# A change to a kernel

A Trainium2 kernel in raw Bass. Each change is traced through the code before it is run; then its result is given, and at the end why.

## The inputs

From the reference program:

~~~python
D_MODEL = 1024
BATCH = 1
SEQ = 512
DEPTH = 2
GRID_W = 64
CTX_LEN = 256
N_MIXERS = 2
N_CONV_LAYERS = (DEPTH + 1) // 2
N_ATTN_LAYERS = DEPTH // 2
CONV_WIDTH = 31
HEAD_DIM = 64
N_HEADS = D_MODEL // HEAD_DIM
N_KV_HEADS = N_HEADS // 4
GQA_GROUP = N_HEADS // N_KV_HEADS
QKV_DIM = (N_HEADS + 2 * N_KV_HEADS) * HEAD_DIM
WINDOW = 128
BLOCK = 128
ROPE_BASE = 10000.0
D_FF = 2816
FFN_CONV_WIDTH = 3
EPS = 1e-6
NEG = -1e30
DEPTH_2 = 1
MEM_LEN = 256
RMS_EPS = 1e-6
F_GROUPS = 8
F_GROUP_DIM = 64
F_WIDTH = F_GROUPS * F_GROUP_DIM
MLA_HEADS = 8
QK_NOPE_DIM = 64
QK_ROPE_DIM = 32
V_HEAD_DIM = 64
Q_LORA_RANK = 384
KV_LORA_RANK = 256
ROPE_THETA = 10000.0
Q_BLOCK = 128
MLA_OUT = MLA_HEADS * V_HEAD_DIM
MIX_WIDTH = F_WIDTH + MLA_OUT
IN_WIDTH = F_WIDTH + Q_LORA_RANK + KV_LORA_RANK + QK_ROPE_DIM
IN_SPLITS = (F_WIDTH, F_WIDTH + Q_LORA_RANK, F_WIDTH + Q_LORA_RANK + KV_LORA_RANK)
MEM_HEADS = 4
MEM_HEAD_DIM = D_MODEL // MEM_HEADS
N_EXPERTS = 16
CAPACITY_FACTOR = 2
def setup_inputs(seed=0):
    out = dict(first_inputs(seed))
    for name, value in second_inputs(seed + 1).items():
        if name != "x":
            out[name + "_2"] = value
    return out
def setup_inputs(seed=0):
    import zlib
    import numpy as np
    out = dict(_drawn_inputs(seed))
    spreads = {}
    factors = {'norm1_g': 3.033,
     'conv_b_pw1': 7.6,
     'conv_b_dw': 4.733,
     'conv_ln_g': 2.764,
     'conv_ln_b': 7.015,
     'conv_b_pw2': 5.133,
     'attn_sink': 64.0,
     'ffn_b_dw': 3.63,
     'g_mix_2': 4.56,
     'g_q_lat_2': 8.0,
     'g_kv_lat_2': 8.0,
     'g_mem_q_2': 8.0,
     'g_mem_kv_2': 8.0,
     'g_ffn_2': 4.058,
     'g_final_2': 8.017}
    for name, (base, spread) in spreads.items():
        noise = np.random.default_rng([zlib.crc32(name.encode()), seed]).standard_normal(out[name].shape)
        drawn = base * np.exp(spread * noise) if base else spread * noise
        out[name] = jnp.asarray(drawn.astype(out[name].dtype))
    for name, factor in factors.items():
        out[name] = (out[name] * factor).astype(out[name].dtype)
    return out
~~~

## The kernel

This version passes the check below. Parts that the changes do not touch are left out, as marked.

~~~python
import math
from contextlib import contextmanager
import numpy as np
import concourse.bass as bass
from concourse import mybir
F32 = mybir.dt.float32
F32R = mybir.dt.float32r
I32 = mybir.dt.int32
ACT = mybir.ActivationFunctionType
ALU = mybir.AluOpType
AX = mybir.AxisListType
P = 128
D = 1024
KD = D // P
# ... lines 15 to 30 left out
RAWS, SPLITS = 4, 2
# ... lines 32 to 36 left out
for _name, _n in (("norm1_0", 16), ("norm2_0", 16), ("norm1_1", 16), ("norm2_1", 16), ("ada_b0", 96), ("ada_b1", 96),
                  ("b_pw1", 16), ("w_dw", 8 * CONV_TAPS), ("b_dw", 8), ("ln_g", 8), ("ln_b", 8), ("b_pw2", 8),
                  ("ffn0", 44 * 4), ("ffn1", 44 * 4), ("sink", HEADS), ("g_mix", 16), ("g_mem", 16), ("g_ffn", 16),
                  ("g_q", 3), ("g_kv", 2), ("cond", 16), ("final_1", 8), ("freq", 1), ("slot", 1), ("final_2", 8)):
# ... lines 41 to 59 left out
class Program:
    def __init__(self, nc, dram):
# ... lines 62 to 65 left out
        self.raw_landed = [nc_sem(f"raw_landed{i}") for i in range(RAWS)]
# ... lines 67 to 70 left out
        self.expert_landed = [nc_sem(f"expert_landed{i}") for i in range(RAWS)]
# ... lines 72 to 82 left out
        self.RAW = self.at("RAW", [P, RAWS, SLOT], F32, at)
        at += RAWS * SLOT * 4
# ... lines 85 to 99 left out
        self.PS = nc.alloc_psum_tensor("PS", [P, 4, 1024], F32)
# ... lines 101 to 126 left out
    def prm(self, name, index=0, n=1):
        a = PARAMS[name][0]
        return self.PRM[:, bass.ds(a + index, n)]
# ... lines 130 to 140 left out
def f32(ap):
    return ap.bitcast(F32)
# ... lines 143 to 153 left out
def ahead(g, i, s, by):
    if isinstance(i, int) and 4 * i + s + by >= g.n:
# ... lines 156 to 159 left out
def load_ahead(prog, sp, g, i, s):
    to, u = ahead(g, i, s, RAWS)
    if to is None:
        return
    slot = (g.base + s) % RAWS
    sp.wait_ge(prog.weights_lo, g.base + 4 * i + s + 1)
    sp.dma_start(prog.RAW[:, slot, 0:to.length], to.src[u]).then_inc(prog.raw_landed[slot], 16)
def split_hi_ahead(prog, act, g, i, s):
    to, _ = ahead(g, i, s, SPLITS)
# ... lines 169 to 171 left out
    act.wait_ge(prog.raw_landed[at % RAWS], 16 * (i + at // RAWS + 1))
    act.wait_ge(prog.unit_done, g.base + 4 * i + s + 1)
    act.activation(prog.WHI[:, at % SPLITS, 0:to.length], prog.RAW[:, at % RAWS, 0:to.length],
                   ACT.Copy).then_inc(prog.weights_hi, 1)
def split_lo_ahead(prog, dve, g, i, s):
    to, _ = ahead(g, i, s, SPLITS)
# ... lines 178 to 182 left out
    dve.tensor_tensor(prog.WLO[:, at % SPLITS, 0:to.length], prog.RAW[:, at % RAWS, 0:to.length],
                      f32(prog.WHI[:, at % SPLITS, 0:to.length]), ALU.subtract).then_inc(prog.weights_lo, 1)
def multiply(prog, pe, g, i, s, xh, xl, segments, psum_free):
    slot = (g.base + s) % SPLITS
    pe.wait_ge(prog.weights_lo, g.base + 4 * i + s + 1)
    pe.wait_ge(psum_free, 4 * i + s + 1)
    last = None
    for k in range(g.k):
        wh = prog.WHI[:, slot, k * P:(k + 1) * P]
        wl = prog.WLO[:, slot, k * P:(k + 1) * P]
# ... lines 193 to 197 left out
def multiply_all(prog, pe, g, xh, xl, segments, psum_free, before, wait=lambda i, s: None):
# ... lines 199 to 208 left out
    for k in range(g.k):
        pe.wait_ge(before.lo, k + 1)
        for s in range(2):
            slot = (g.base + s) % SPLITS
            wh, wl = (w[:, slot, k * P:(k + 1) * P] for w in (prog.WHI, prog.WLO))
# ... lines 214 to 245 left out
class Ada:
# ... lines 247 to 261 left out
    def multiply(self, pe):
        prog, PS = self.prog, self.prog.PS
        pe.nop().then_inc(self.kept, 2)
# ... lines 265 to 280 left out
    def keep(self, act):
        act.nop().then_inc(self.turned, 2)
# ... lines 283 to 304 left out
def condition(prog, first):
    with prog.block("ada") as block:
# ... lines 307 to 309 left out
        def _(sp):
            ada.load(sp)
            sp.dma_start(prog.X[:], prog.dram["xT"]).then_inc(prog.raw_landed_x, 16)
            for u in range(RAWS):
                sp.dma_start(prog.RAW[:, u, 0:first.length], first.src[u]).then_inc(prog.raw_landed[u], 16)
# ... lines 315 to 319 left out
        def _(act):
            ada.keep(act)
            for u in range(SPLITS):
                act.wait_ge(prog.raw_landed[u], 16)
                act.activation(prog.WHI[:, u, 0:first.length], prog.RAW[:, u, 0:first.length],
                               ACT.Copy).then_inc(prog.weights_hi, 1)
        @block.vector
        def _(dve):
            ada.finish(dve, [(0, 0, 2)], [(0, 0)]).wait()
            for u in range(SPLITS):
                dve.wait_ge(prog.weights_hi, u + 1)
                dve.tensor_tensor(prog.WLO[:, u, 0:first.length], prog.RAW[:, u, 0:first.length],
                                  f32(prog.WHI[:, u, 0:first.length]), ALU.subtract).then_inc(prog.weights_lo, 1)
class Norm:
    def __init__(self, prog, gain, shift, segments):
# ... lines 335 to 343 left out
        self.rstd_done, self.normed, self.full = prog.sem("rstd"), prog.sem("normed"), prog.sem("full")
        self.hi, self.lo = prog.sem("hi"), prog.sem("lo")
    def on_scalar(self, act):
# ... lines 347 to 352 left out
        for k in range(KD):
# ... lines 354 to 359 left out
            ins.then_inc(self.full, 1)
            act.wait_ge(self.full, k + 1)
# ... lines 362 to 368 left out
    def on_vector(self, dve):
# ... lines 370 to 372 left out
        for k in range(KD + 1):
            if k < KD:
                if k >= 2:
                    dve.wait_ge(self.full, k - 1)
# ... lines 377 to 393 left out
def gated_projection(prog, g, before):
    with prog.block("pw1") as block:
        before = before()
# ... lines 397 to 420 left out
        def _(dve):
            dve.nop().then_inc(gated, 2)
# ... lines 423 to 450 left out
        def _(pe):
# ... lines 452 to 455 left out
            pe.nop().then_inc(psum_free, g.n)
# ... lines 457 to 494 left out
class LayerNormSilu:
    def __init__(self, prog):
# ... lines 497 to 499 left out
        self.full = reg.take("FULL", [P, 2, TOK])
# ... lines 501 to 505 left out
        self.normed, self.act_full = prog.sem("normed"), prog.sem("full")
        self.hi, self.lo = prog.sem("hi"), prog.sem("lo")
    def on_scalar(self, act):
# ... lines 509 to 517 left out
        for k in range(KD):
# ... lines 519 to 521 left out
            act.activation(self.full[:, k % 2, :], self.tmp[:, k % 2, :], ACT.Silu, bias=self.prog.prm("ln_b", k),
                           scale=self.prog.prm("ln_g", k)).then_inc(self.act_full, 1)
            act.wait_ge(self.act_full, k + 1)
            act.activation(self.prog.XNH[:, k, :], self.full[:, k % 2, :], ACT.Copy).then_inc(self.hi, 1)
# ... lines 526 to 535 left out
    def on_vector(self, dve):
# ... lines 537 to 544 left out
        for k in range(KD + 1):
# ... lines 546 to 551 left out
            if k >= 1:
                dve.wait_ge(self.hi, k)
                dve.tensor_tensor(self.prog.XNL[:, k - 1, :], self.full[:, (k - 1) % 2, :], f32(self.prog.XNH[:, k - 1, :]),
                                  ALU.subtract).then_inc(self.lo, 1)
def project(prog, g, xh, xl, segments, gate=None, bias=None, before=None):
    with prog.block(g.name) as block:
        before = before and before()
# ... lines 559 to 601 left out
        def _(pe):
            if before is not None:
                before.on_tensor(pe)
            pe.nop().then_inc(psum_free, 4)
            multiply_all(prog, pe, g, xh, xl, lambda u: segments, psum_free, before)
def ffn_up(prog, g, layer, group, segments, before=None):
    tok = segments[-1][1]
    with prog.block("up") as block:
        before = before and before()
# ... lines 611 to 640 left out
        def _(dve):
            dve.nop().then_inc(y_free, 2)
            dve.nop().then_inc(psum_free, 4)
# ... lines 644 to 670 left out
def collect(prog, g, segments_of, dest_of, loads=(), before=None):
    with prog.block(g.name) as block:
        before = before and before()
# ... lines 674 to 698 left out
        def _(pe):
            if before is not None:
                before.on_tensor(pe)
            pe.nop().then_inc(psum_free, 4)
            multiply_all(prog, pe, g, prog.XNH, prog.XNL, segments_of, psum_free, before)
def window_qkv(prog, g, before):
# ... lines 705 to 712 left out
    def kind(u):
        return u if isinstance(u, int) and u >= KD else 0
# ... lines 715 to 719 left out
def window_rope(prog):
    with prog.block("rope") as block:
        reg = prog.region(prog.attn.at_, prog.top)
        part = reg.take("PART", [P, 2, LAT])
# ... lines 724 to 762 left out
def window_attention(prog):
    with prog.block("attn") as block:
# ... lines 765 to 773 left out
        PS = prog.PS
# ... lines 775 to 799 left out
        def _(pe):
            pe.nop().then_inc(attended, 2)
            pe.nop().then_inc(exped, 2)
            pe.nop().then_inc(copied, 1)
            pe.nop().then_inc(out_free, 1)
            pe.nop().then_inc(turned, 2)
# ... lines 806 to 951 left out
EXPERTS, CAPACITY = 16, 64
# ... lines 953 to 976 left out
        PS = prog.PS
# ... lines 978 to 1018 left out
def latents(prog):
    with prog.block("latents") as block:
# ... lines 1021 to 1028 left out
        U, PS = prog.UT, prog.PS
        squared, summed, root, done = prog.sem("squared"), prog.sem("summed"), prog.sem("root"), prog.sem("done")
# ... lines 1031 to 1052 left out
        def _(dve):
            step = Steps(dve, done)
# ... lines 1055 to 1080 left out
def latent_attention(prog):
    with prog.block("mla") as block:
# ... lines 1083 to 1095 left out
        U, PS = prog.UT, prog.PS
# ... lines 1097 to 1103 left out
        def two(slot):
            return PS[r, slot, :].rearrange("p (h t) -> p h t", h=2)
# ... lines 1106 to 1119 left out
        def _(pe):
            pe.nop().then_inc(exped, 2)
            pe.nop().then_inc(copied, 1)
            pe.nop().then_inc(out_free, 1)
            pe.nop().then_inc(turned, 2)
# ... lines 1125 to 1178 left out
        def _(dve):
            steps = Steps(dve, step, 2 * UNITS)
            dve.nop().then_inc(roped, 1)
# ... lines 1182 to 1237 left out
def memory_attention(prog):
    with prog.block("mem") as block:
# ... lines 1240 to 1246 left out
        PS = prog.PS
# ... lines 1248 to 1259 left out
        def _(pe):
            pe.nop().then_inc(attended, 1)
            pe.nop().then_inc(exped, 2)
            pe.nop().then_inc(copied, 1)
            pe.nop().then_inc(out_free, 1)
            pe.nop().then_inc(turned, 2)
# ... lines 1266 to 1362 left out
class Moe:
    def __init__(self, prog):
# ... lines 1365 to 1367 left out
        self.RAW = prog.at("RAWM", [P, RAWS, HALF_K * 512], F32, at)
        at += RAWS * HALF_K * 512 * 4
# ... lines 1370 to 1375 left out
def router(prog):
    moe = prog.moe = Moe(prog)
    with prog.block("router") as block:
# ... lines 1379 to 1396 left out
        PS, E = prog.PS, slice(0, EXPERTS)
        halves = [(x, t, h) for t in range(NT) for x in range(2) for h in range(2)]
        @block.sync
        def _(sp):
            sp.dma_start(R[:], prog.dram["router"]).then_inc(loaded, 16)
            sp.dma_start(prog.IOTA[:], prog.dram["iota"]).then_inc(loaded, 16)
            for j in range(RAWS):
                sp.dma_start(moe.RAW[:, j, :], prog.dram["experts"][j]).then_inc(prog.expert_landed[j], 16)
# ... lines 1405 to 1466 left out
            then(dve.tensor_tensor(L[:], pl, wide(stats[:, 0, :]), ALU.subtract))
            dve.wait_ge(exped, 1)
            then(dve.reduce_sum(stats[:, 0, :], L[:], AX.X))
            then(dve.reciprocal(stats[:, 1, :], stats[:, 0, :]))
            dve.tensor_tensor(L[:], L[:], wide(stats[:, 1, :]), ALU.mult).then_inc(probs, 1)
            dve.wait_ge(rows_kept, 1)
            then(dve.tensor_copy(WORK[E, :], ROW[E, 1, :]))
            for _ in range(CAPACITY // 8):
                then(dve.max(TOP[E, :], WORK[E, :]))
                then(dve.match_replace(WORK[E, :], TOP[E, :], WORK[E, :], -1.0))
            then(dve.tensor_scalar(SEL[E, :], WORK[E, :], 0.0, None, ALU.is_lt))
            then(dve.tensor_tensor_scan(RANK[E, :], SEL[E, :], ZERO[E, :], 0.0, ALU.add, ALU.add))
            dve.tensor_tensor(ROW[E, 0, :], RANK[E, :], SEL[E, :], ALU.mult).then_inc(slots, 1)
def gather(prog):
    moe = prog.moe
    with prog.block("gather") as block:
        NT = LAT // P
        hot, gathered = prog.sem("hot"), prog.sem("gathered")
        kept = [prog.sem("kept_by_act"), prog.sem("kept_by_dve")]
        work = [(k, x) for k in range(KD) for x in range(2)]
        @block.vector
        def _(dve):
            for t in range(NT):
                dve.tensor_tensor(moe.S[:, t, :].rearrange("p (e s) -> p e s", s=CAPACITY),
                                  prog.IOTA[:].unsqueeze(1).to_broadcast([P, EXPERTS, CAPACITY]),
                                  prog.SLOT_T[:, t, :].unsqueeze(2).to_broadcast([P, EXPERTS, CAPACITY]),
                                  ALU.is_equal).then_inc(hot, 1)
            for n, (k, x) in enumerate(work):
                if n % 2 == 1:
                    dve.wait_ge(gathered, n + 1)
                    dve.tensor_copy(moe.XS[:, :, k, x * 64:(x + 1) * 64],
                                    prog.PS[:, n % 4, :].rearrange("p (e s) -> p e s", s=CAPACITY)).then_inc(kept[1], 1)
        @block.scalar
        def _(act):
            for n, (k, x) in enumerate(work):
                if n % 2 == 0:
                    act.wait_ge(gathered, n + 1)
                    act.activation(moe.XS[:, :, k, x * 64:(x + 1) * 64],
                                   prog.PS[:, n % 4, :].rearrange("p (e s) -> p e s", s=CAPACITY), ACT.Copy).then_inc(kept[0], 1)
        @block.tensor
        def _(pe):
            for n, (k, x) in enumerate(work):
                if n >= 4:
                    pe.wait_ge(kept[n % 2], n // 2 - 1)
                src = (prog.HTH, prog.HTL)[x]
                for t in range(NT):
                    if n == 0:
                        pe.wait_ge(hot, t + 1)
                    for half in range(2):
                        last = pe.matmul(prog.PS[:, n % 4, half * 512:(half + 1) * 512], src[:, t, k * P:(k + 1) * P],
                                         moe.S[:, t, half * 512:(half + 1) * 512], start=(t == 0), stop=(t == NT - 1))
                last.then_inc(gathered, 1)
def experts(prog):
    moe = prog.moe
    with prog.block("moe") as block:
        reg = prog.region(moe.scratch, prog.top)
        ROWS = reg.take("ROWS", [P, 2, LAT])
        XU, XG = reg.take("XU", [P, KD, P], F32R), reg.take("XG", [P, KD, P], F32R)
        HT = reg.take("HT", [P, KD, P], F32R)
        HS = reg.take("HS", [P, KD, CAPACITY])
        SIL = reg.take("SIL", [P, KD, CAPACITY])
        A, B = reg.take("A", [P, D]), reg.take("B", [P, D])
        YH, YL = reg.take("YH", [P, D], F32R), reg.take("YL", [P, D], F32R)
        ST = reg.take("ST", [P, LAT], F32R)
        prod = reg.take("PROD", [P, LAT])
        gate = reg.take("GATE", [P, 2])
        SUM2 = reg.take("SUM2", [P, P])
        RAW, WHI, WLO, XS, PS, X = moe.RAW, moe.WHI, moe.WLO, moe.XS, prog.PS, prog.X
        w_hi, w_lo, done = prog.sem("w_hi"), prog.sem("w_lo"), prog.sem("done")
        u_staged, g_staged = prog.sem("u_staged"), prog.sem("g_staged")
        rows_landed, hot, gated = prog.sem("rows_landed"), prog.sem("hot"), prog.sem("gated")
        a_kept, b_kept, a_turned, b_turned = (prog.sem(n) for n in ("a_kept", "b_kept", "a_turned", "b_turned"))
        silu, hidden, h_hi, h_lo, y_hi, y_lo = (prog.sem(n) for n in ("silu", "hidden", "h_hi", "h_lo", "y_hi", "y_lo"))
        scattered, added, consts, zeroed = prog.sem("scattered"), prog.sem("added"), prog.sem("consts"), prog.sem("zeroed")
        PART = 8
        ROUND, last_e = 3 * PART, EXPERTS - 1
        RING = 2 * SPLITS
        A_SLOT, B_SLOT, A_TURNED, B_TURNED, Y_SLOT = 0, 1, 2, 3, 3
        QUARTERS = (1, 2, 1, 2)
        def rounds(eng, body):
# ... lines 1547 to 1554 stand in the diff
        def _(sp):
            sp.dma_start(SUM2[:], prog.dram["sum2"]).then_inc(consts, 16)
            def load_rows(e):
                sp.dma_start(ROWS[:], prog.dram["rows"][e].partition_broadcast(P)).then_inc(rows_landed, 16)
            def load(unit, j):
                sp.wait_ge(w_lo, 2 * unit + 2 * j + 2)
                sp.dma_start(RAW[:, j % RAWS, :], prog.dram["experts"][unit + j + RAWS]).then_inc(prog.expert_landed[j % RAWS], 16)
            load_rows(0)
            for j in range(PART // 2):
                load(0, j)
            def body(e, start, n):
# ... lines 1566 to 1571 stand in the diff
                        load_rows(e + 1)
            rounds(sp, body)
        @block.gpsimd
        def _(pool):
            pool.tensor_copy(XG[:], XS[:, 0, :, :]).then_inc(g_staged, 1)
            pool.tensor_copy(XU[:], XS[:, 0, :, :]).then_inc(u_staged, 1)
            pool.wait_ge(done, PART)
            pool.tensor_copy(XG[:], XS[:, 1, :, :]).then_inc(g_staged, 1)
            with pool.Fori(0, EXPERTS - 2) as e:
                pool.wait_ge(done, ROUND * e + 2 * PART)
                pool.tensor_copy(XU[:], XS[:, e + 1, :, :]).then_inc(u_staged, 1)
                pool.wait_ge(done, ROUND * e + 3 * PART)
                pool.tensor_copy(XG[:], XS[:, e + 2, :, :]).then_inc(g_staged, 1)
            pool.wait_ge(done, ROUND * (EXPERTS - 2) + 2 * PART)
            pool.tensor_copy(XU[:], XS[:, EXPERTS - 1, :, :]).then_inc(u_staged, 1)
        @block.tensor
        def _(pe):
            def half_unit(start, h, x, slot):
                part = h % PART
# ... lines 1591 to 1596 stand in the diff
                                         stop=(k0 + k == KD - 1 and n == 1))
                last.then_inc(done, 1)
            def turn(x, slot, ready, quarter):
                for k in (2 * quarter, 2 * quarter + 1):
                    last = pe.matmul(PS[:, slot, k * P:(k + 1) * P], x[:, k * P:(k + 1) * P], SUM2[:], start=True, stop=True)
                last.then_inc(ready, 1)
            def turn_b(e, quarter):
                if quarter == 0:
                    pe.wait_ge(b_kept, e + 1)
                    pe.wait_ge(y_lo, e + 1)
                turn(B, B_TURNED, b_turned, quarter)
            def scatter(e, quarter):
                if quarter == 0:
                    pe.wait_ge(hot, e + 1)
                    pe.wait_ge(y_lo, e + 1)
                if quarter >= 2:
                    pe.wait_ge(added, 4 * e + quarter)
                for k in range(2):
                    for n, y in enumerate((YH, YL)):
                        last = pe.matmul(PS[:, QUARTERS[quarter], k * 512:(k + 1) * 512],
                                         y[:, (2 * quarter + k) * P:(2 * quarter + k + 1) * P], ST[:], start=(n == 0), stop=(n == 1))
                last.then_inc(scattered, 1)
            def body(e, start, n):
                pe.wait_ge(u_staged, e + 1)
                pe.wait_ge(added, 4 * e + 1)
                for h in range(n):
                    if n == ROUND and h == PART:
                        pe.wait_ge(g_staged, e + 2)
                    if h == n - PART:
                        pe.wait_ge(h_lo, e + 1)
                    if h < PART:
                        half_unit(start, h, XU, B_SLOT)
                    elif h < n - PART:
# ... lines 1630 to 1641 stand in the diff
                    if h in scatter_at(n):
                        pe.wait_ge(silu, e + 1)
                        scatter(e, scatter_at(n).index(h))
            pe.wait_ge(consts, 16)
            pe.wait_ge(zeroed, 3)
            pe.nop().then_inc(added, 1)
            pe.wait_ge(g_staged, 1)
            for h in range(PART):
                half_unit(0, h, XG, A_SLOT)
            rounds(pe, body)
            pe.wait_ge(added, 4 * EXPERTS + 1)
            for quarter in range(4):
                scatter(EXPERTS, quarter)
        @block.scalar
        def _(act):
            def split(units_before, start, h):
                j = h // 2
# ... lines 1659 to 1664 stand in the diff
                for h in range(n):
                    if not over(e, h + RING):
                        split(1 + 3 * e, start, h + RING)
                    if h == 7:
                        act.wait_ge(done, start + PART)
                        act.activation(B[:], PS[:, B_SLOT, :], ACT.Copy).then_inc(b_kept, 1)
# ... lines 1671 to 1677 stand in the diff
                        act.wait_ge(done, start + 2 * PART)
                        act.activation(A[:], PS[:, A_SLOT, :], ACT.Copy).then_inc(a_kept, 1)
                act.wait_ge(done, start + n)
                act.wait_ge(gated, e + 1)
                act.activation(YH[:], PS[:, Y_SLOT, :], ACT.Copy, scale=gate[:, 0:1]).then_inc(y_hi, 1)
            act.wait_ge(zeroed, 1)
            for y in (YH, YL):
                act.activation(y[:].rearrange("p (a b) -> p a b", a=2), prod[:].unsqueeze(1).to_broadcast([P, 2, LAT]),
                               ACT.Copy).then_inc(zeroed, 1)
            for h in range(RING):
                split(0, 0, h)
            for h in range(PART):
                split(0, 0, h + RING)
            act.wait_ge(done, PART)
            act.activation(A[:], PS[:, A_SLOT, :], ACT.Copy).then_inc(a_kept, 1)
            prog.use_table_of(act, ACT.Silu)
            rounds(act, body)
        @block.vector
        def _(dve):
            def split(start, h):
                j = h // 2
# ... lines 1699 to 1704 stand in the diff
                dve.wait_ge(scattered, 4 * e + quarter + 1)
                dve.tensor_tensor(X[:, 2 * quarter:2 * quarter + 2, 0:LAT],
                                  PS[:, QUARTERS[quarter], :].rearrange("p (k t) -> p k t", k=2),
                                  X[:, 2 * quarter:2 * quarter + 2, 0:LAT], ALU.add).then_inc(added, 1)
            def body(e, start, n):
                full = n == ROUND
                for h in range(n):
                    if not over(e, h + RING):
                        split(start, h + RING)
                    if h - 1 in scatter_at(n):
                        add(e, scatter_at(n).index(h - 1))
                    if h == (11 if full else 7):
                        dve.wait_ge(b_turned, 4 * e + 4)
                        dve.wait_ge(silu, e + 1)
                        dve.tensor_tensor(HS[:], PS[:, B_TURNED, :].rearrange("p (k s) -> p k s", s=P)[:, :, 0:CAPACITY],
                                          SIL[:], ALU.mult).then_inc(hidden, 1)
# ... lines 1721 to 1727 stand in the diff
                        dve.tensor_tensor_reduce(prod[:], f32(ST[:]), ROWS[:, 1, :], 1.0, 0.0, ALU.mult, ALU.add,
                                                 gate[:, 0:1]).then_inc(gated, 1)
                dve.wait_ge(y_hi, e + 1)
                dve.scalar_tensor_tensor(YL[:], PS[:, Y_SLOT, :], gate[:, 0:1], f32(YH[:]), ALU.mult, ALU.subtract).then_inc(y_lo, 1)
            dve.memset(prod[:], 0.0).then_inc(zeroed, 1)
            dve.wait_ge(zeroed, 3)
            dve.tensor_copy(ST[:], prod[:]).then_inc(hot, 1)
            dve.nop().then_inc(y_lo, 1)
            for h in range(RING):
                split(0, h)
            for h in range(PART):
                split(0, h + RING)
            rounds(dve, body)
            for quarter in range(4):
                add(EXPERTS, quarter)
def build(nc, dram, out, until=None, dump=()):
    prog = Program(nc, dram)
    gemms = {n: Gemm(n, dram[n], k) for n, k in GEMMS}
    order = list(gemms.values())
    for a, b in zip(order, order[1:]):
        b.base, a.next = a.base + a.n, b
    def mod(layer, section):
        m = prog.MOD[layer]
        return lambda u, t: m[:, bass.ds(8 * section + u, 1), t]
    def shift(layer, section):
        return prog.MOD[layer][:, 8 * section:8 * section + 8, :]
    stages = []
    add = lambda name, f: stages.append((name, f))
    add("start", lambda: start(prog))
    add("ada", lambda: condition(prog, order[0]))
    normed = lambda *a: lambda: Norm(prog, *a)
    add("pw1", lambda: gated_projection(prog, gemms["pw1"], normed(prog.GAIN[0][0], shift(0, 0), BOTH)))
    add("conv", lambda: depthwise(prog))
    add("pw2", lambda: project(prog, gemms["pw2"], prog.XNH, prog.XNL, BOTH, mod(0, 2),
                               lambda u, t: prog.G1B[:, bass.ds(u, 1), t],
                               before=lambda: LayerNormSilu(prog)))
    for grp in range(2):
        add(f"up0{grp}", lambda grp=grp: ffn_up(prog, gemms[f"up0{grp}"], 0, grp, BOTH,
                                                  None if grp else normed(prog.GAIN[0][1], shift(0, 3), BOTH)))
        add(f"down0{grp}", lambda grp=grp: project(prog, gemms[f"down0{grp}"], prog.HH, prog.HL, BOTH, mod(0, 5)))
    add("qkv", lambda: window_qkv(prog, gemms["qkv"], normed(prog.GAIN[1][0], shift(1, 0), BOTH)))
    add("rope", lambda: window_rope(prog))
    add("attn", lambda: window_attention(prog))
    add("wo", lambda: project(prog, gemms["wo"], prog.XNH, prog.XNL, LATENT, mod(1, 2)))
    for grp in range(2):
        add(f"up1{grp}", lambda grp=grp: ffn_up(prog, gemms[f"up1{grp}"], 1, grp, LATENT,
                                                  None if grp else normed(prog.GAIN[1][1], shift(1, 3), LATENT)))
        add(f"down1{grp}", lambda grp=grp: project(prog, gemms[f"down1{grp}"], prog.HH, prog.HL, LATENT, mod(1, 5)))
    add("final_1", lambda: rescale(prog, prog.prm("final_1", 0, 8)))
    add("w_in", lambda: mixing_input(prog, gemms["w_in"], normed(prog.prm3("g_mix", 2), None, LATENT)))
    add("fourier", lambda: fourier(prog))
    add("latents", lambda: latents(prog))
    add("mla", lambda: latent_attention(prog))
    add("w_out", lambda: project(prog, gemms["w_out"], prog.XNH, prog.XNL, LATENT))
    add("mem_in", lambda: memory_inputs(prog, gemms, normed(prog.prm3("g_mem", 2), None, BOTH)))
    add("mem_attn", lambda: memory_attention(prog))
    add("mem_o", lambda: project(prog, gemms["mem_o"], prog.XNH, prog.XNL, LATENT))
    add("norm_moe", lambda: norm(prog, prog.prm3("g_ffn", 2), None, LATENT))
    add("router", lambda: router(prog))
    add("gather", lambda: gather(prog))
    add("moe", lambda: experts(prog))
    add("end", lambda: rescale(prog, prog.prm("final_2", 0, 8), out))
    for name, f in stages:
        f()
        if name == until:
            break
    if dump:
        dumped = prog.sem("dumped")
        with nc.Block("dump") as block:
            @block.sync
            def _(sp):
                for get, to in dump:
                    sp.dma_start(to, get(prog)).then_inc(dumped, 16)
                sp.wait_ge(dumped, 16 * len(dump))
SCRATCH = {"rows": (EXPERTS, 2, LAT)}
GEMMS = [("pw1", 8), ("pw2", 8), ("up00", 8), ("down00", HID), ("up01", 8), ("down01", HID), ("qkv", 8), ("wo", 8),
         ("up10", 8), ("down10", HID), ("up11", 8), ("down11", HID), ("w_in", 8), ("w_out", 8), ("memq", 8), ("memk", 8), ("memv", 8),
         ("mem_o", 8)]
def units(w):
    k, m = w.shape
# ... lines 1808 to 1835 left out
def layouts(x, c, ctx, c_ctx, ada_w, ada_b, norm1_g, norm2_g, final_g, conv_w_pw1, conv_b_pw1, conv_w_dw, conv_b_dw,
# ... lines 1837 to 1879 left out
    turn = np.outer(n, n) % LAT * (2 * np.pi / LAT)
    dft = np.stack([np.cos(turn), -np.sin(turn)], axis=1) / np.sqrt(LAT)
    a["dft"] = dft.reshape(LAT // P, P, 2, LAT).transpose(1, 0, 2, 3).astype(np.float32)
    turn = np.outer(n[:64], n[:64]) % 64 * (2 * np.pi / 64)
    a["group_dft"] = np.stack([np.kron(np.eye(2), np.cos(turn)), np.kron(np.eye(2), np.sin(turn))], axis=1).astype(np.float32) / 8
# ... lines 1885 to 1911 left out
    prm["slot"] = (np.arange(P) % CAPACITY + 1.0)[:, None]
# ... lines 1913 to 1931 left out
~~~

## The check

Each version is built for the chip and then run in the instruction-level simulator with its race detector on. The run must end, and the outputs must be finite and agree with the reference within bounds. A version can fail by a data race, a semaphore race, a deadlock, NaN or inf, wrong values, a read of memory that it has not written, or a refusal by the build. The simulator fills memory that was never written with NaN and refuses most reads of bytes that still belong to an earlier tile.

## Change 1, to the kernel above

~~~diff
--- before.py
+++ after.py
@@ -1547,8 +1547,13 @@
             with eng.Fori(0, last_e) as e:
                 body(e, PART + ROUND * e, ROUND)
             body(last_e, PART + ROUND * last_e, 2 * PART)
+        PLAIN = (13, 15, 19, 22)
+        TURN_A, TURN_B = (0, 2, 4, 6), (8, 9, 10, 11)
         def scatter_at(n):
-            return (13, 15, 17, 19) if n == ROUND else (8, 9, 10, 11)
+            return (14, 16, 18, 20) if n == ROUND else (8, 9, 10, 11)
+        def plain(start, h):
+            h = h % ROUND
+            return h in PLAIN and not isinstance(start, int)
         def over(e, h):
             return isinstance(e, int) and e == last_e and h >= 2 * PART
         @block.sync
@@ -1566,6 +1571,8 @@
                 for j in range(n // 2):
                     if over(e, 2 * (j + RAWS)):
                         continue
+                    if plain(start, 2 * j) or plain(start, 2 * j + 1):
+                        sp.wait_ge(done, start + 2 * j + 2)
                     load(PART // 2 + ROUND // 2 * e, j)
                     if j == ROUND // 2 - 1:
                         sp.wait_ge(gated, e + 1)
@@ -1591,6 +1598,11 @@
                 out_half, k0 = part // 4, 2 * (part % 4)
                 pe.wait_ge(w_lo, start + h + 1)
                 for k in range(2):
+                    if plain(start, h):
+                        last = pe.matmul(PS[:, slot, out_half * 512:(out_half + 1) * 512], f32(x[:, k0 + k, :]),
+                                         RAW[:, h // 2 % RAWS, h % 2 * 1024 + k * 512:h % 2 * 1024 + (k + 1) * 512],
+                                         start=(k0 + k == 0), stop=(k0 + k == KD - 1))
+                        continue
                     for n, w in enumerate((WHI, WLO)):
                         last = pe.matmul(PS[:, slot, out_half * 512:(out_half + 1) * 512], x[:, k0 + k, :],
                                          w[:, h % RING, k * 512:(k + 1) * 512], start=(k0 + k == 0 and n == 0),
@@ -1630,12 +1642,12 @@
                         half_unit(start, h, XG, A_SLOT)
                     else:
                         half_unit(start, h, HT, Y_SLOT)
-                    if h in (0, 2, 4, 6):
+                    if h in TURN_A:
                         if h == 0:
                             pe.wait_ge(a_kept, e + 1)
-                        turn(A, A_TURNED, a_turned, h // 2)
-                    if n == ROUND and PART <= h < PART + 4:
-                        turn_b(e, h - PART)
+                        turn(A, A_TURNED, a_turned, TURN_A.index(h))
+                    if n == ROUND and h in TURN_B:
+                        turn_b(e, TURN_B.index(h))
                     if n != ROUND and h == PART - 1:
                         for quarter in range(4):
                             turn_b(e, quarter)
@@ -1659,6 +1671,10 @@
                 act.wait_ge(prog.expert_landed[j % RAWS], 16 * (units_before + j // RAWS) + 16)
                 if not (isinstance(start, int) and start == 0 and h < RING):
                     act.wait_ge(done, start + h - RING + 1)
+                if plain(start, h):
+                    act.wait_ge(w_hi, start + h)
+                    act.nop().then_inc(w_hi, 1)
+                    return
                 act.activation(WHI[:, h % RING, :], RAW[:, j % RAWS, h % 2 * 1024:h % 2 * 1024 + 1024], ACT.Copy).then_inc(w_hi, 1)
             def body(e, start, n):
                 full = n == ROUND
@@ -1671,7 +1687,7 @@
                         act.wait_ge(a_turned, 4 * e + 4)
                         act.activation(SIL[:], PS[:, A_TURNED, :].rearrange("p (k s) -> p k s", s=P)[:, :, 0:CAPACITY],
                                        ACT.Silu).then_inc(silu, 1)
-                    if h == (11 if full else 7):
+                    if h == (12 if full else 7):
                         act.wait_ge(hidden, e + 1)
                         act.activation(HT[:, :, 0:CAPACITY], HS[:], ACT.Copy).then_inc(h_hi, 1)
                     if full and h == 15:
@@ -1699,6 +1715,10 @@
                 dve.wait_ge(w_hi, start + h + 1)
                 if not (isinstance(start, int) and start == 0 and h < RING):
                     dve.wait_ge(done, start + h - RING + 1)
+                if plain(start, h):
+                    dve.wait_ge(w_lo, start + h)
+                    dve.nop().then_inc(w_lo, 1)
+                    return
                 dve.tensor_tensor(WLO[:, h % RING, :], RAW[:, j % RAWS, h % 2 * 1024:h % 2 * 1024 + 1024],
                                   f32(WHI[:, h % RING, :]), ALU.subtract).then_inc(w_lo, 1)
             def add(e, quarter):
@@ -1721,7 +1741,7 @@
                     if h == (12 if full else 7):
                         dve.wait_ge(h_hi, e + 1)
                         dve.tensor_tensor(HT[:, :, CAPACITY:P], HS[:], f32(HT[:, :, 0:CAPACITY]), ALU.subtract).then_inc(h_lo, 1)
-                    if h == scatter_at(n)[3] + 2:
+                    if h == min(scatter_at(n)[3] + 2, n - 1):
                         dve.wait_ge(rows_landed, 16 * e + 16)
                         dve.tensor_scalar(ST[:], ROWS[:, 0, :], prog.prm("slot"), None, ALU.is_equal).then_inc(hot, 1)
                         dve.wait_ge(hot, e + 2)
~~~

### Trace

1. Hunks in diff order.
 - Helpers: `PLAIN`, `TURN_A`, `TURN_B`, `plain`; full-round scatter halves become 14, 16, 18, 20.
 - SP: a wait on `done` before some loads into `RAW`.
 - PE `half_unit`: halves 13, 15, 19, 22 of a looped round use `f32(x)` times `RAW`, with no WHI/WLO.
 - PE body: turns indexed through tuples.
 - ACT split: a plain half becomes a wait plus `nop` on `w_hi`; the `HT` copy moves to h 12.
 - DVE split: the same on `w_lo`; the `ST` rebuild is at `min(scatter_at(n)[3] + 2, n - 1)`.

2. Do all engines agree on which halves are plain? `plain` takes `h % ROUND` and a non-integer `start`. In the Fori, `start` is `PART + ROUND * e`, a register expression; the prologue passes 0 and the last round an integer, so both are never plain. Splits run at h + 4, so values 4 to 27 occur; 24 to 27 wrap to 0 to 3, which are not in `PLAIN`. The last Fori trip hands halves 0 to 3 to the integer round, split in the ordinary way. PE, ACT, DVE and SP agree on every half.

3. Are the operands legal and the indices right? Half 13: part 5, out_half 1, k0 2, RAW slot 13//2 % 4 = 2, columns 1024 to 2047. Half 15: slot 3, k0 6. Half 19: part 3, out_half 0, k0 6, slot 1. Half 22: part 6, out_half 1, k0 4, slot 3, columns 0 to 1023. The split uses the same slot, `j % RAWS`, and unit base 4 + 12e is a multiple of 4. Both operands are float32, stationary [128,128] and moving [128,512], so each output is one bank; `turn` already multiplies F32 by F32. Nothing illegal appears.

4. Does mixing the two forms in one accumulation break it? `start` is true only where k0+k is 0; plain k0 values are 2, 6, 6, 4, so the opening matmul stays the ordinary one with n == 0. Half 15 closes its group at k 7 with `stop`, and half 19 likewise; the Trainium skill says the last flag has no effect on the bits. Scatters between them write slots 1 and 2 and the groups live in slots 0 and 3, so no clear touches an open group. The value is x times w, which the hi/lo pair summed to. `last.then_inc(done, 1)` is still reached after `continue`, so `done` rises by one per half.

5. Who orders the landing of `RAW` before PE reads it? ACT waits on `expert_landed`, then `act.wait_ge(w_hi, start + h)` and `nop` raises `w_hi` to start+h+1. DVE waits for `w_hi >= start+h+1`, then `w_lo >= start+h`, and raises `w_lo`. PE waits for `w_lo >= start+h+1`. The chain is complete.

6. Can the `nop` overtake an earlier split? The Trainium skill's PSUM page warns that a sequencer increment may fire while a prior engine instruction is in flight. For half 13, ACT first waits for w_hi to reach start+13, which needs the copy of half 12 to have completed; DVE does the same on `w_lo`. Each semaphore has one incrementing engine, so no count can be met by a different increment.

7. Can SP overwrite `RAW` under a PE read? Loads with a plain half: j = 6 (12, 13), 7 (14, 15), 9 (18, 19), 11 (22, 23). They wait for `done >= start+2j+2`: start+14, 16, 20, 24, each one past the odd half's index, so both halves have finished. The other loads keep `w_lo`, enough since only ACT and DVE read those units. Ordered.

8. Do the SP waits make a cycle? Load 6 brings unit 10 (halves 20, 21), needed by ACT at iteration 16. It waits for half 13, whose unit 6 came from load 2. Load 7 waits for half 15 and brings unit 11, needed at iteration 18. Load 9 waits for half 19 and brings the next round's halves 2 and 3, split at iterations 22 and 23. Load 11 waits for half 23, whose unit came from load 7. Each wait precedes the need.

9. Does the move of `HT` to ACT h 12 deadlock? DVE h 11 does split(15), waits for `b_turned` 4e+4 (PE's turn after half 11), and raises `hidden`. ACT h 12 does split(16) first, so `w_hi` reaches start+17, then waits for `hidden`. DVE h 12 does split(16), then waits for `h_hi`. PE needs `h_lo` only at h 16, and splits up to 15 are finished at iteration 11. No cycle.

10. Scatters: q0 at 14 writes slot 1, whose B was copied before `turn_b` at half 8; q1 at 16 writes slot 2 after `silu`. q2 at 18 waits for added 4e+2, from DVE's add at iteration 15; that iteration waits for done start+16, already met. q3 at 20 waits for added 4e+3, from iteration 17, which needs half 17 and the scatter at 16. All precede.

11. Is `ST` rewritten too early? The full round rebuilds it at min(22, 23) = 22, after the add at 21 waited for the fourth scatter. The short round uses min(13, 15) = 13, after the add at 12. `gated` then comes at iteration 22 or later in the block; ACT waits for it after its loop, and SP after load 11. DVE's iteration-22 split needs ACT's iteration 22, which does not wait on `gated`. Closed.

12. Are `WHI`/`WLO` ring slots disturbed? Half 13's slot 1 keeps half 9's data, unread by PE for 13; half 17 writes it after `done` reaches start+14. Pool's refills of XU and XG still wait on `done`, which counts the plain halves.

13. ACT's silu condition sits on a left-out line, but the A turns remain at 0, 2, 4, 6, so its supply is unchanged. `TURN_B` gives the same halves 8 to 11.

14. The riskiest new access is PE's direct read of `RAW`; it is closed ahead by the nop chain and behind by `sp.wait_ge(done, start + 2 * j + 2)`. No fault was met, so the forecast is a pass, with small doubt over the mixed-dtype accumulation.

Verdict before the run: it passes the check (chance of passing: 88 in 100).

### Result

The version passed the check.

## Why change 1 passed

A near version failed with a semaphore race:

~~~text
SemaphoreRace: Activation (I-18054) increments semaphore 152:w_hi_31 from 21 to 22 and is not ordered after DVE (I-18289)'s wait for it >= 21, which can be met by Activation (I-18049) (incremented it to 21) and also by this update: on hardware the wait may pass after either.
~~~

From that version to this one:

~~~diff
--- before.py
+++ after.py
@@ -1673,4 +1673,5 @@
                     act.wait_ge(done, start + h - RING + 1)
                 if plain(start, h):
+                    act.wait_ge(w_hi, start + h)
                     act.nop().then_inc(w_hi, 1)
                     return
@@ -1716,4 +1717,5 @@
                     dve.wait_ge(done, start + h - RING + 1)
                 if plain(start, h):
+                    dve.wait_ge(w_lo, start + h)
                     dve.nop().then_inc(w_lo, 1)
                     return
~~~

The riskiest new thing is a sequencer `nop` raising a count that engine instructions also raise. Per the Trainium skill's PSUM page, a nop's increment can fire while an earlier engine instruction is still in flight. For a plain half the version therefore waits first: `act.wait_ge(w_hi, start + h)` before `act.nop().then_inc(w_hi, 1)`, and `dve.wait_ge(w_lo, start + h)` before its own nop.

The near version lacks both lines. Its message shows an increment of `w_hi` from 21 to 22. With `start` 8 in the first looped round, that is half 13, the first in `PLAIN`; so I-18054 is likely its nop and I-18049 the `WHI` copy of half 12, counting to 21. DVE's I-18289 waits for 21, which is `start + 12 + 1`. Unordered, either increment may meet it, so DVE could subtract with `WHI` before the copy has landed (that outcome: not run).

With the wait, the nop cannot count until `w_hi` is 21, so only the copy can meet DVE's wait. The rule is the message's, backed by the skill page. The `w_lo` line does the same for PE's wait on half 12's `WLO`; no message names it. Reads of `RAW` stay ordered ahead through this chain and behind by `sp.wait_ge(done, start + 2 * j + 2)`.

On a chip. No chip run of this version is shown, and a pass in the simulator leaves that open.

The trace in hindsight. The forecast was right. Step 6 decided it: it asked whether the nop could overtake a split and closed this with the wait for `start + 13`, half 12's copy.

Its last reason is false: "Each semaphore has one incrementing engine, so no count can be met by a different increment." In the near version both increments named, I-18049 and I-18054, are Activation's, and either could meet the wait; the `wait_ge` line, not the single engine, excludes this.

Step 13 is false that the SiLU condition sits on a left-out line: by the hunk's line numbers `act.wait_ge(a_turned, 4 * e + 4)` is line 1671, which follows the `B` copy on line 1670, so it stands under the printed `if h == 7:`. The A turns end at half 6, so that wait is supplied, and so is the `silu` wait on which the chain of step 9 leans. The pass settles the doubt of step 14 over mixed-dtype accumulation for the simulator only.

To carry over. When a `nop` takes the place of an engine instruction in raising a shared counter, check that a wait for the count left by the previous engine instruction on that engine, or an explicit drain of that engine, comes before it, or else that it is ordered after the waits that this count is to meet. One incrementing engine does not by itself order the increments.
